# A change to a kernel

A Trainium2 kernel in raw Bass. Each change is traced through the code before it is run; then its result is given, and at the end why.

## The inputs

From the reference program:

~~~python
D_MODEL = 1024
BATCH = 1
SEQ = 1024
DEPTH = 1
CHUNK = 64
N_MEM = 256
QBLK = 128
HEAD_DIM = 64
GROUP_W = D_MODEL // 4
D_MIX = 4 * GROUP_W
DIFF_HEADS = GROUP_W // HEAD_DIM
DIFF_QK = HEAD_DIM // 2
CONV_CH = GROUP_W
CONV_K = 31
SWA_HEADS = GROUP_W // HEAD_DIM
SWA_KV_HEADS = max(1, SWA_HEADS // 2)
SWA_WINDOW = 128
SWA_WINDOW_CHUNKS = SWA_WINDOW // CHUNK
FOX_HEADS = GROUP_W // HEAD_DIM
IN_SIZES = (DIFF_HEADS * 2 * DIFF_QK, DIFF_HEADS * 2 * DIFF_QK, DIFF_HEADS * HEAD_DIM,
            2 * CONV_CH,
            SWA_HEADS * HEAD_DIM, SWA_KV_HEADS * HEAD_DIM, SWA_KV_HEADS * HEAD_DIM,
            FOX_HEADS * HEAD_DIM, FOX_HEADS * HEAD_DIM, FOX_HEADS * HEAD_DIM, FOX_HEADS)
N_IN = sum(IN_SIZES)
X_HEADS = 4
X_HEAD_DIM = D_MODEL // X_HEADS
N_EXPERTS = 64
N_GROUPS = 8
TOPK_GROUPS = 4
TOP_K = 6
D_EXPERT = D_MODEL // 4
N_SHARED = 1
D_SHARED = N_SHARED * D_EXPERT
ROUTED_SCALE = 2.5
EXPERT_BLOCK = 128
DEEPNORM_ALPHA = (2 * DEPTH) ** 0.25
~~~

The reference program's inputs, by name, type and shape:

~~~text
x: float32 [1, 1024, 1024]
mem: float32 [1, 256, 1024]
ln_in_g: float32 [1024]
ln_in_b: float32 [1024]
w_in: float32 [1, 1024, 2564]
diff_lq1: float32 [1, 32]
diff_lk1: float32 [1, 32]
diff_lq2: float32 [1, 32]
diff_lk2: float32 [1, 32]
diff_subln_g: float32 [1, 64]
conv_w: float32 [1, 31, 256]
conv_b: float32 [1, 256]
conv_ln_g: float32 [1, 256]
conv_ln_b: float32 [1, 256]
swa_sink: float32 [1, 4]
fox_fb: float32 [1, 4]
w_out: float32 [1, 1024, 1024]
ln1_g: float32 [1, 1024]
ln1_b: float32 [1, 1024]
xq: float32 [1, 1024, 1024]
xkv: float32 [1, 1024, 2048]
xo: float32 [1, 1024, 1024]
ln2_g: float32 [1, 1024]
ln2_b: float32 [1, 1024]
router_w: float32 [1, 1024, 64]
router_bias: float32 [1, 64]
exp_wg: float32 [1, 64, 1024, 256]
exp_wu: float32 [1, 64, 1024, 256]
exp_wd: float32 [1, 64, 256, 1024]
sh_wg: float32 [1, 1024, 256]
sh_wu: float32 [1, 1024, 256]
sh_wd: float32 [1, 256, 1024]
ln3_g: float32 [1, 1024]
ln3_b: float32 [1, 1024]
~~~

## The kernel

This version passes the check below. Parts that the changes do not touch are left out, as marked.

~~~python
from contextlib import ExitStack
import concourse.bass as bass
from concourse import mybir
F32 = mybir.dt.float32
F32R = mybir.dt.float32r
BF16 = mybir.dt.bfloat16
I32 = mybir.dt.int32
ACT = mybir.ActivationFunctionType
ALU = mybir.AluOpType
AX = mybir.AxisListType
P = 128
S = 1024
D = 1024
NT = S // P
KD = D // P
HALF = 512
CHUNK = 64
N_MEM = 256
CONV_K = 31
PAD = CONV_K - 1
X_HEADS = 4
N_EXP = 64
# ... lines 23 to 41 left out
R_CONVB, R_CLNG, R_CLNB, R_SUBG, R_CONVW = 48, 50, 52, 54, 55
N_ROWS = R_CONVW + 2 * CONV_K
DIFF_STEPS = 2 * NT * 2
FOX_LOG_AT = DIFF_STEPS + 14
U = 1024
# ... lines 47 to 84 left out
def build(nc, ins, out, h_res, h_table, acc):
    STEPS, PLAN = make_plan()
    NS = len(STEPS)
    item_of, n_items = {}, 0
    for kind, what in PLAN:
# ... lines 90 to 105 left out
    ATT_CHUNKS = n_chunks
    CH_LN = {("in", 0): 1, ("in", 1): 1 + KD, ("1", 0): ATT_CHUNKS}
# ... lines 108 to 114 left out
    IT_MEM = ATT_ITEMS
    IT_XQ = IT_MEM + 4
    IT_X = IT_XQ + 8
# ... lines 118 to 123 left out
    IT_ROUTE = IT_X + 16
    IT_SH = IT_ROUTE + 1
    with ExitStack() as ctx:
        def sb(name, shape, dt=F32):
            return ctx.enter_context(nc.sbuf_tensor(name, shape, dt))
        def sem(name):
            return ctx.enter_context(nc.semaphore(name))
        W_SLOT = KD * 260
        N_W = 3
# ... lines 133 to 139 left out
        def placed(name, first, *shape, dt=F32R):
            return nc.alloc_sbuf_tensor_at(name, [P, *shape], dt, offset=arena_at + 4 * first)
        hT = cut(8 * U).rearrange("p (k s) -> p k s", k=KD)
# ... lines 143 to 159 left out
        big_w = qkv1.rearrange("p (k c) -> p k c", k=KD)
# ... lines 161 to 172 left out
        sig = probs_flat.rearrange("p (c s) -> p c s", c=4)
        cols = sb("cols", [P, N_ROWS])
# ... lines 175 to 201 left out
        psum = ctx.enter_context(nc.psum_tensor("psum", [P, 8, 512], F32))
        wide = [psum[:, 2 * n:2 * n + 2, :].rearrange("p a b -> p (a b)") for n in range(2)]
        ptb = [psum[:, 4 + n, :] for n in range(2)]
# ... lines 205 to 210 left out
        w_loaded = [sem(f"w_loaded{n}") for n in range(N_W)]
# ... lines 212 to 221 left out
        wide_full = sem("wide_full")
        wide_read = sem("wide_read")
        pt_full = sem("pt_full")
        pt_copied = sem("pt_copied")
# ... lines 226 to 229 left out
        glu_done = sem("glu_done")
# ... lines 231 to 238 left out
        bigw_loaded = sem("bigw_loaded")
        w_in = ins["w_in"].rearrange("o (k p) n -> p (o k) n", p=P)
        xq = ins["xq"].rearrange("o (k p) n -> p (o k) n", p=P)
        xkv = ins["xkv"].rearrange("o (k p) n -> p (o k) n", p=P)
        def slot_view(n, width):
            return w_ring[:, n, 0:KD * width].rearrange("p (k c) -> p k c", k=KD)
        w_loads = []
        use_of = {}
# ... lines 247 to 277 left out
        for n in range(8):
            all_items[("m", n)] = IT_MEM + n // 2
            all_items[("xq", n)] = IT_XQ + n
# ... lines 281 to 283 left out
        last_item = [max(all_items[u] for u in use_of if use_of[u] == n) for n in range(len(w_loads) - 1)]
        RMS_OF = {}
        n_max = 0
        for s in range(NS):
            for m in range(2 if STEPS[s][1] == "diff" else 1):
                RMS_OF[(s, m)] = n_max
                n_max += 1
        SLOT_OF = {0: 0, 1: 1, 2: 0, 3: 1, 4: 0}
# ... lines 292 to 298 stand in the diff
            w_count.append(per_slot[n % N_W])
        conv_done = sem("conv_done")
        cln_full, cln_stat, cln_std, cln_xn = sem("cln_full"), sem("cln_stat"), sem("cln_std"), sem("cln_xn")
# ... lines 302 to 305 left out
        mix_full, mix_read = sem("mix_full"), sem("mix_read")
        xmax, xprobs_ready = sem("xmax"), sem("xprobs_ready")
        rw_loaded, bias_loaded = sem("rw_loaded"), sem("bias_loaded")
# ... lines 309 to 314 left out
        out_stored = sem("out_stored")
        gu_loaded = [sem(f"gu_loaded{n}") for n in range(2)]
        wd_loaded = [sem(f"wd_loaded{n}") for n in range(2)]
# ... lines 318 to 323 stand in the diff
        y_full, y_ready, scattered = sem("y_full"), sem("y_ready"), sem("scattered")
        moe_setup, moe_step = sem("moe_setup"), sem("moe_step")
        pool_pace, sp_pace, out_scale = sem("pool_pace"), sem("sp_pace"), sem("out_scale")
        out_norm = sem("out_norm")
        rw = misc[:, 0:KD * N_EXP].rearrange("p (k e) -> p k e", k=KD)
        rbias = misc[:, KD * N_EXP:KD * N_EXP + N_EXP]
        logitsT = probs_flat[0:N_EXP, 0:U]
# ... lines 331 to 370 left out
        idx_now = sb("idx_now", [P, 2], I32)
        gate_now = sb("gate_now", [P, 2])
        idx_tmp = sb("idx_tmp", [P, 2, 2])
# ... lines 374 to 379 stand in the diff
        gu_lo = [placed(f"gu_lo{n}", 16 * U + 4 * U * n, KD, 2 * D_EXP) for n in range(2)]
        xgT_hi = placed("xgT_hi", 34 * U, 2, KD, P)
        xgT_lo = placed("xgT_lo", 14 * U, 2, KD, P)
# ... lines 383 to 386 left out
        def bcast(name, n):
            return ins[name].rearrange("(o n) -> o n", o=1).broadcast_to([P, n]) \
                if len(ins[name].shape) == 1 else ins[name].broadcast_to([P, n])
        @block.sync
        def _(sp):
            x_dram = ins["x"].rearrange("b (t p) d -> t p (b d)", p=P)
            res_dram = h_res.rearrange("(t p) d -> t p d", p=P)
# ... lines 394 to 400 stand in the diff
            for r, g, b in ((0, "ln_in_g", "ln_in_b"), (16, "ln1_g", "ln1_b"), (32, "ln2_g", "ln2_b")):
                for row, name in ((r, g), (r + 8, b)):
                    src = ins[name]
# ... lines 404 to 406 left out
            for row, name in ((R_CONVB, "conv_b"), (R_CLNG, "conv_ln_g"), (R_CLNB, "conv_ln_b")):
                param_rows(row, ins[name].rearrange("o (k p) -> (o k) p", p=P))
            for half in range(2):
                sp.dma_start(rows[R_SUBG:R_SUBG + 1, 64 * half:64 * half + 64],
# ... lines 411 to 417 stand in the diff
            sp.dma_start(sink[:, :], bcast("swa_sink", 4)).then_inc(params_loaded, 16)
            sp.dma_start(foxb[:, :], bcast("fox_fb", 4)).then_inc(params_loaded, 16)
            def load_gb(g, b):
# ... lines 421 to 432 left out
            def load_w(n):
                width, parts = w_loads[n]
                if n >= N_W:
                    sp.wait_ge(wide_full, last_item[n - N_W] + 1)
                if n == len(w_loads) - 1:
                    sp.dma_start(w_ring[:, n % N_W, 0:2 * D].rearrange("p (k c) -> p k c", k=2),
                                 ins["sh_wd"].rearrange("o (k p) c -> p (o k) c", p=P)
                                 ).then_inc(w_loaded[n % N_W], 16)
                    return
                for c, m, src in parts:
                    sp.dma_start(slot_view(n % N_W, width)[:, :, c:c + m], src).then_inc(w_loaded[n % N_W], 16)
            for n in range(N_W):
                load_w(n)
            store_residual(0)
            for n in range(N_W, 10):
                load_w(n)
            first4 = STEPS.index((4, "fox", 1, 0, 0))
            sp.wait_ge(pv_done, first4)
            sp.dma_start(big_w, ins["w_out"].rearrange("o (k p) c -> p (o k) c", p=P)).then_inc(bigw_loaded, 16)
            sp.wait_ge(aug_ready, 2)
            load_gb("ln1_g", "ln1_b")
            sp.wait_ge(pv_done, NS)
# ... lines 455 to 457 left out
            sp.wait_ge(rms_done, 2)
            for n in range(2):
# ... lines 460 to 469 stand in the diff
            sp.wait_ge(wide_full, x_item[("xs", 7)] + 1)
            load_residual(2)
# ... lines 472 to 476 left out
            exp_gu = [ins[n].rearrange("o e (k p) f -> (o e) p k f", p=P) for n in ("exp_wg", "exp_wu")]
            exp_d = ins["exp_wd"].rearrange("o e (k p) c -> (o e) p k c", p=P)
            def load_expert(e, slot):
                for n in range(2):
                    sp.dma_start(gu_w[slot][:, :, D_EXP * n:D_EXP * n + D_EXP],
                                 exp_gu[n][bass.ds(e, 1)].rearrange("o p k f -> p (o k) f")
                                 ).then_inc(gu_loaded[slot], 16)
            def load_expert_down(e, slot):
                sp.dma_start(wd_w[slot], exp_d[bass.ds(e, 1)].rearrange("o p k c -> p (o k) c")
                             ).then_inc(wd_loaded[slot], 16)
# ... lines 487 to 523 left out
        def _(pool):
            chain = [0]
            def link(made):
                chain[0] += 1
                made.then_inc(pool_step, 1)
                pool.wait_ge(pool_step, chain[0])
# ... lines 530 to 543 left out
            def residual(ln, staged):
# ... lines 545 to 548 left out
                for t in range(NT):
                    pool.wait_ge(ln_done, NT * ln + t + 1)
                    if staged:
                        if NT * ln + t >= 2:
                            pool.wait_ge(res_stored[t % 2], 16 * ((NT * ln + t) // 2))
                        dst = res_tmp[:, t % 2, :]
                    else:
                        dst = src[:, t, :]
# ... lines 557 to 597 left out
            pool.dma_start(acc[S:S + P, :], y_exp[:, 0, :]).then_inc(scattered, 16)
            pool.wait_ge(scattered, 32)
            pool.wait_ge(h_stored, 16 * NT)
            def gather(slot, wait):
                pool.indirect_dma_start(xg[:, slot, :], None, h_table[:, :],
                                        bass.IndirectOffsetOnAxis(ap=idx_new[:, slot:slot + 1], axis=0)
                                        ).then_inc(gathered[slot], 16)
# ... lines 605 to 633 left out
        def _(pe):
            def transposes(chunk, blocks):
                if chunk >= 2:
                    pe.wait_ge(pt_copied, chunk - 1)
                for dst, src in blocks:
                    mm = nc.tensor.transpose(dst, src, ident[0:src.shape[0], 0:src.shape[0]])
                mm.then_inc(pt_full, 1)
# ... lines 641 to 643 left out
            transposes(0, [(ptb[0][:, 0:N_ROWS], rows[0:N_ROWS, :])])
            def ln_transposes(which, half, done):
                pe.wait_ge(ln_done, done)
                for k in range(KD):
# ... lines 648 to 661 stand in the diff
                                              start=(k == 0), stop=(k == KD - 1))
                return mm
            def projection(what):
# ... lines 665 to 671 stand in the diff
                if what[0] == "v":
                    if what[1] == 0:
                        tiles, n0, n, stride = range(4 * what[2], 4 * what[2] + 4), 0, 256, 256
# ... lines 675 to 678 left out
                    for a, t in enumerate(tiles):
                        for k in range(KD):
                            mm = nc.tensor.matmul(dst[:, a * stride:a * stride + n], hT[:, k, P * t:P * t + P],
                                                  w[:, k, n0:n0 + n], start=(k == 0), stop=(k == KD - 1))
                else:
                    second = what[0] == "g" or (what[0] == "k" and what[1] != 2) or what == ("q", 3)
                    mm = transposed_projection(dst, w, P if second else 0)
                mm.then_inc(wide_full, 1)
            def scores(s):
                group, kind, pair, parity, tile = STEPS[s]
                keys = key_tiles(kind, tile)
                slot = SLOT_OF[group]
                pe.wait_ge(wide_read, GROUP_READY[group] + 1)
                if kind == "fox":
                    pe.wait_ge(aug_ready, group - 2)
                for m in range(2 if kind == "diff" else 1):
                    item = item_of[("s", s, m)]
                    pe.wait_ge(wide_read, item - 1)
                    dst = wide[item % 2]
# ... lines 698 to 710 left out
                    mm = nc.tensor.matmul(dst[:, n - P:n], ident_b[:, :],
                                          (mask_causal if kind == "fox" else mask_chunk)[:, :],
                                          start=False, stop=True)
                    mm.then_inc(wide_full, 1)
# ... lines 715 to 724 left out
            def values(s):
# ... lines 726 to 730 left out
                dst = (obank, sbank)[s // 2 % 2][64 * parity:64 * parity + 64, 0:P]
                vc = 64 * pair if kind == "swa" else P * pair + 64 * parity
                for n, part in enumerate(parts):
                    pe.wait_ge(pt_copied, chunk_of[s] + n + 1)
                    for b, kt in enumerate(part):
                        j = 4 * n + b
                        mm = nc.tensor.matmul(dst, VAL[kind][:, kt, vc:vc + 64], probsT[:, s % 2, j, :],
                                              start=(j == 0), stop=(j == len(keys) - 1))
                mm.then_inc(pv_done, 1)
            def cumulate():
                item = item_of["cum"]
# ... lines 742 to 744 left out
                for half in range(2):
                    last = 4 * half + 3
                    for t in range(last + 1):
                        c0 = max(P * t, HALF * half)
                        n = HALF * (half + 1) - c0
                        src = tri_ones[:, 0:n] if P * t >= HALF * half else tri_ones[:, P:P + n]
                        mm = nc.tensor.matmul(wide[item % 2][:, c0:c0 + n], fstat[:, t, :], src,
# ... lines 752 to 764 left out
            pe.wait_ge(wide_read, ATT_ITEMS)
            pe.wait_ge(conv_done, 2 * CONV_K)
            for h in range(2):
                for n in range(4):
                    for c in range(2):
                        mm = nc.tensor.transpose(wide[h][:, 256 * n + P * c:256 * n + P * c + P],
                                                 zc[:, c, P * (4 * h + n):P * (4 * h + n) + P], ident[:, :])
                mm.then_inc(cln_full, 1)
            for h in range(2):
                pe.wait_ge(cln_xn, h + 1)
                for c in range(2):
                    for n in range(4):
                        mm = nc.tensor.transpose(wide[h][:, HALF * c + P * n:HALF * c + P * n + P],
                                                 cln_x[:, h, n, P * c:P * c + P], ident[:, :])
                mm.then_inc(cln_back, 1)
            for c in range(2):
                pe.wait_ge(sq_ready, c + 1)
                pe.wait_ge(cln_act, c + 1)
                for half in range(2):
                    mm = nc.tensor.matmul(wide[c][:, HALF * half:HALF * half + HALF], blk_ones,
                                          squares[:, c, HALF * half:HALF * half + HALF], start=True, stop=True)
                mm.then_inc(rms_full, 1)
            def output_projection(first, src, tile):
                n = first + tile
                if tile >= 2:
                    pe.wait_ge(mix_read, n - 1)
                for c in range(2):
                    for k in range(KD):
                        mm = nc.tensor.matmul(wide[tile % 2][:, HALF * c:HALF * c + HALF],
# ... lines 794 to 796 left out
                mm.then_inc(mix_full, 1)
            pe.wait_ge(bigw_loaded, 16)
# ... lines 799 to 802 left out
            ln_transposes("1", 0, NT + 4)
# ... lines 804 to 806 left out
            for n in range(4):
                c = CH_MEM + n
                transposes(c, [(ptb[c % 2][:, 256 * a + P * m:256 * a + P * m + P],
                                mem_nat[:, m, P * (2 * n + a):P * (2 * n + a) + P])
                               for a in range(2) for m in range(2)])
# ... lines 812 to 817 stand in the diff
                    pe.wait_ge(wide_read, item - 1)
                for a in range(2):
                    dst = wide[item % 2][:, HALF * (n % 2) + 256 * a:HALF * (n % 2) + 256 * a + 256]
                    for k in range(KD):
                        lhs, rhs = (w[:, k, P * a:P * a + P], memT[:, k, :]) if n < 4 \
                            else (memT[:, k, P * a:P * a + P], w[:, k, :])
# ... lines 824 to 835 stand in the diff
                pe.wait_ge(wide_read, max(item - 1, IT_XQ + 8))
                for n in range(4):
                    for k in range(2):
                        mm = nc.tensor.matmul(wide[item % 2][:, 256 * n:256 * n + 256],
                                              qxT[:, 2 * head + k, P * (4 * half + n):P * (4 * half + n) + P],
                                              kmT[:, 2 * head + k, :], start=(k == 0), stop=(k == 1))
                mm.then_inc(wide_full, 1)
            def x_values(u):
                head = u // 2
                item = x_item[("xo", u)]
# ... lines 846 to 850 left out
                pe.wait_ge(pt_copied, CH_X + 2 * u + 2)
                pe.wait_ge(wide_read, item - 1)
                for a in range(2):
                    for m in range(2):
                        c = 256 * head + P * a
                        mm = nc.tensor.matmul(wide[item % 2][:, HALF * a:HALF * a + HALF], vm[:, m, c:c + P],
                                              xprobsT[:, u % 2, m, :], start=(m == 0), stop=(m == 1))
                mm.then_inc(wide_full, 1)
            for what, u in X_ORDER:
                (x_scores if what == "xs" else x_values)(u)
            pe.wait_ge(bigw_loaded, 32)
            pe.wait_ge(wide_read, IT_X + 16)
            for t in range(5):
                output_projection(NT, yT, t)
# ... lines 865 to 875 stand in the diff
                pe.wait_ge(wide_read, IT_SH + n - 1)
                transposed_projection(wide[(IT_SH + n) % 2], w, P * what[1]).then_inc(wide_full, 1)
                if n == 0:
                    pe.wait_ge(wide_read, IT_ROUTE + 1)
                    c = CH_ROUTE
                    transposes(c, [(ptb[c % 2][:, N_EXP * t:N_EXP * t + N_EXP], logitsT[:, P * t:P * t + P])
# ... lines 882 to 888 left out
            pe.wait_ge(w_loaded[last % N_W], w_count[last])
            wd_sh = w_ring[:, last % N_W, 0:2 * D].rearrange("p (k c) -> p k c", k=2)
            pe.wait_ge(hs_ready, 2)
            pe.wait_ge(wide_read, IT_SH + 4)
            for t in range(NT):
# ... lines 894 to 897 left out
                if t >= 2:
                    pe.wait_ge(mix_read, 2 * NT + t - 1)
                for c in range(2):
                    for k in range(2):
                        mm = nc.tensor.matmul(wide[t % 2][:, HALF * c:HALF * c + HALF],
                                              hs[:, k, P * t:P * t + P], wd_sh[:, k, HALF * c:HALF * c + HALF],
                                              start=(k == 0), stop=(k == 1))
                mm.then_inc(mix_full, 1)
            def frames_of_block(b, count, read):
# ... lines 907 to 909 left out
                for t in range(NT):
                    mm = nc.tensor.matmul(sbank[:, 8 * b:8 * b + 6], onehot[:, b, t, :], slot_cols[:, b, t, :],
                                          start=(t == 0), stop=(t == NT - 1))
                mm.then_inc(idx_full, 1)
            def rows_transposed(b, landed, free):
                pe.wait_ge(gathered[b], landed)
                for n in range(2):
                    if free is not None:
                        pe.wait_ge(xt_copied, free + n)
                    for a in range(4):
                        k = 4 * n + a
                        mm = nc.tensor.transpose(ptb[n][:, P * a:P * a + P], xg[:, b, P * k:P * k + P],
                                                 ident[:, :])
                    mm.then_inc(xt_full, 1)
            pe.wait_ge(table_ready, 1)
            pe.wait_ge(pt_copied, CH_MOE)
            pe.wait_ge(mix_read, 3 * NT)
# ... lines 927 to 930 left out
            with pe.Fori(0, turns) as i:
                for b in range(2):
                    pe.wait_ge(xt_copied, 4 * i + 2 * b + 2)
                    pe.wait_ge(gu_split, 2 * GU_PARTS * i + GU_PARTS * b + GU_PARTS)
                    for k in range(KD):
                        for n, (x, w) in enumerate(((xgT_hi, gu_hi), (xgT_hi, gu_lo), (xgT_lo, gu_hi))):
                            mm = nc.tensor.matmul(wide[0][:, HALF * b:HALF * b + HALF], x[:, b, k, :],
                                                  w[b][:, k, :], start=(k == 0 and n == 0),
                                                  stop=(k == KD - 1 and n == 2))
                    mm.then_inc(gu_full, 1)
# ... lines 941 to 943 left out
                    for k in range(2):
                        mm = nc.tensor.transpose(obank[:, 256 * b + P * k:256 * b + P * k + P],
                                                 h_exp[:, b, P * k:P * k + P], ident[:, :])
                    mm.then_inc(ht_full, 1)
# ... lines 948 to 950 left out
                    for c in range(2):
                        for k in range(2):
                            mm = nc.tensor.matmul(wide[1][:, HALF * c:HALF * c + HALF], hT_exp[:, b, k, :],
                                                  wd_w[b][:, k, HALF * c:HALF * c + HALF],
                                                  start=(k == 0), stop=(k == 1))
                    mm.then_inc(y_full, 1)
        @block.scalar
# ... lines 958 to 965 stand in the diff
            def ln_copy(which, half, k):
# ... lines 967 to 978 stand in the diff
                    ln_root(0, 4 + k // 2)
            for k in range(KD):
                ln_copy("in", 1, k)
            def item_full(item):
                act.wait_ge(wide_full, item + 1)
            def augment(pair, slot):
                for p in range(2):
                    row, at0 = 32 * (2 * pair + p), (64, 0)[p]
                    nc.scalar.copy(Q[slot][at0:at0 + 1, p, :], cumT[row:row + 1, :])
                    last = nc.scalar.mul(K[slot][at0 + 32:at0 + 33, p, :], cumT[row:row + 1, :], -1.0)
                last.then_inc(aug_ready, 1)
            def projected(what):
                item = item_of[what]
# ... lines 992 to 995 left out
                slot = SLOT_OF[group]
# ... lines 997 to 1027 left out
                last.then_inc(wide_read, 1)
                if what == ("k", 5):
                    augment(1, 0)
            def exponentials(s):
# ... lines 1032 to 1037 left out
                for m in range(2 if kind == "diff" else 1):
                    item = item_of[("s", s, m)]
# ... lines 1040 to 1067 left out
            for kind, what in PLAN:
                if kind == "proj":
                    projected(what)
                elif kind == "cum":
                    item_full(item_of[what])
                    nc.scalar.copy(cumT, wide[item_of[what] % 2]).then_inc(wide_read, 1)
                    act.wait_ge(wide_read, item_of[what] + 1)
# ... lines 1075 to 1079 left out
            act.wait_ge(o_read, NS // 2)
# ... lines 1081 to 1094 left out
            for c in range(2):
                act.wait_ge(rms_full, c + 1)
                nc.scalar.activation(root[:, c, :], wide[c], ACT.Ln, bias=LN_EPS).then_inc(rms_log, 1)
# ... lines 1098 to 1106 left out
            for n in range(4):
                c = CH_MEM + n
                chunk_full(c)
                nc.scalar.copy(memT[:, 2 * n:2 * n + 2, :], ptb[c % 2].rearrange("p (k m) -> p k m", k=2)
                               ).then_inc(pt_copied, 1)
            for n in range(4):
                item_full(IT_MEM + n)
                src = wide[(IT_MEM + n) % 2]
                if n < 2:
                    last = nc.scalar.copy(kmT[:, 4 * n:4 * n + 4, :], src.rearrange("p (k m) -> p k m", k=4))
                else:
                    four = src.rearrange("p (r a c) -> p r a c", r=2, a=2)
                    for a in range(2):
# ... lines 1120 to 1131 stand in the diff
                if what == "xs":
                    act.wait_ge(xmax, u + 1)
                    if u >= 2:
# ... lines 1135 to 1139 left out
                    last.then_inc(wide_read, 1)
                else:
# ... lines 1142 to 1144 left out
                    for m in range(2):
                        c = CH_X + 2 * u + m
                        chunk_full(c)
                        nc.scalar.copy(xprobsT[:, u % 2, m, :], ptb[c % 2]).then_inc(pt_copied, 1)
                    item_full(item)
                    k, half = 2 * (u // 2), u % 2
                    nc.scalar.copy(yT[:, k:k + 2, HALF * half:HALF * half + HALF],
                                   src.rearrange("p (a s) -> p a s", a=2)).then_inc(wide_read, 1)
# ... lines 1153 to 1161 left out
            nc.scalar.copy(logitsT, wide[IT_ROUTE % 2][0:N_EXP, :]).then_inc(wide_read, 1)
            chunk_full(CH_ROUTE)
            nc.scalar.activation(rs_scores, ptb[CH_ROUTE % 2].rearrange("p (t e) -> p t e", t=NT),
                                 ACT.Sigmoid).then_inc(pt_copied, 1)
            for m in range(2):
                item_full(IT_SH + 2 * m)
                nc.scalar.activation(hs[:, m, :], wide[(IT_SH + 2 * m) % 2], ACT.Silu).then_inc(wide_read, 1)
# ... lines 1169 to 1171 left out
                nc.scalar.copy(hs_tmp, wide[(IT_SH + 2 * m + 1) % 2]).then_inc(wide_read, 1)
            acc_dram = acc.rearrange("(t p) d -> t p d", p=P)
            for t in range(NT):
                act.wait_ge(mix_read, 2 * NT + t + 1)
                act.dma_start(acc_dram[t], xnorm["2"][:, t, :]).then_inc(acc_stored, 16)
            act.sem_inc(y_ready, 1)
            def copy_rows(b, n, full):
                act.wait_ge(xt_full, full)
                nc.scalar.copy(xgT_hi[:, b, 4 * n:4 * n + 4, :],
                               ptb[n].rearrange("p (k r) -> p k r", k=4)).then_inc(xt_rounded, 1)
# ... lines 1182 to 1192 left out
            with act.Fori(0, turns) as i:
                for b in range(2):
# ... lines 1195 to 1204 left out
                    nc.scalar.copy(y_exp[:, b, :], wide[1]).then_inc(y_ready, 1)
# ... lines 1206 to 1214 left out
        def _(dve):
            chain = [0]
            def link(made):
                chain[0] += 1
                made.then_inc(dve_step, 1)
                dve.wait_ge(dve_step, chain[0])
            def layer_norm_tiles(ln, tile_ready):
                x = xnorm["in" if ln == 0 else str(ln)]
                for t in range(NT + 1):
# ... lines 1224 to 1229 left out
                    if t:
# ... lines 1231 to 1233 left out
                        nc.vector.tensor_scalar(x[:, u, :], x[:, u, :], mv[:, u, 0:1], rstd[:, u:u + 1],
                                                ALU.subtract, ALU.mult).then_inc(ln_done, 1)
            layer_norm_tiles(0, lambda t: dve.wait_ge(x_loaded[t], 16))
            dve.wait_ge(params_loaded, 96)
            for n in range(2):
                last = nc.vector.tensor_tensor_reduce(lamv[:, 2 * n, :], lamv[:, 2 * n, :], lamv[:, 2 * n + 1, :],
                                                      1.0, 0.0, ALU.mult, ALU.add, lam[:, n:n + 1])
            last.then_inc(lam_sum, 1)
            dve.wait_ge(lam_exp, 1)
            link(nc.vector.tensor_tensor(lam[:, 4:5], lam[:, 3:4], lam[:, 2:3], ALU.subtract))
            link(nc.vector.tensor_scalar(lam[:, 5:6], lam[:, 4:5], -LAMBDA_INIT, None, ALU.add))
            neg_lam = lam[:, 5:6]
# ... lines 1246 to 1256 stand in the diff
                if k == 0:
                    dve.wait_ge(glu_done, c + 1)
                    nc.vector.tensor_scalar(zc[:, c, :], z[:, c, 0:S], w, cols[:, R_CONVB + c:R_CONVB + c + 1],
                                            ALU.mult, ALU.add).then_inc(conv_done, 1)
                else:
# ... lines 1262 to 1267 stand in the diff
                for m in range(2 if kind == "diff" else 1):
                    item = item_of[("s", s, m)]
                    dve.wait_ge(wide_full, item + 1)
                    made = nc.vector.tensor_reduce(negm[:, s % 2, m:m + 1], wide[item % 2][:, 0:n], AX.X, ALU.max,
# ... lines 1272 to 1278 left out
            def normalise(s):
# ... lines 1280 to 1284 left out
                dve.wait_ge(wide_read, item_of[("s", s, maps - 1)] + 1)
                if kind == "diff":
# ... lines 1287 to 1289 left out
                    nc.vector.scalar_tensor_tensor(p[:, 0, 0:n], p[:, 0, 0:n], r[:, 0:1], p[:, 1, 0:n],
                                                   ALU.mult, ALU.add).then_inc(probs_ready, 1)
# ... lines 1292 to 1297 left out
                nc.vector.tensor_scalar(p[:, 0, 0:n], p[:, 0, 0:n], r[:, 0:1], None, ALU.mult).then_inc(probs_ready, 1)
# ... lines 1299 to 1304 left out
            def fox_log():
                x = logf[:, 0]
                link(nc.vector.tensor_tensor(x, x, foxb[:, :].unsqueeze(1).broadcast_to([P, NT, 4]), ALU.add))
                nc.vector.scalar_tensor_tensor(logf[:, 1], x, -1.0, x, ALU.mult, ALU.min).then_inc(fox_z, 1)
                dve.wait_ge(res_ready, NT)
                link(nc.vector.memset(fstat, 0.0))
            def fox_log_end():
                dve.wait_ge(fox_l, 1)
                nc.vector.scalar_tensor_tensor(fstat[:, :, 0:P:32], logf[:, 0], 0.0, logf[:, 1],
                                               ALU.min, ALU.subtract).then_inc(fstat_ready, 1)
            for kind, what in PLAN:
                if kind == "scores":
                    if what == FOX_LOG_AT:
                        fox_log()
                    if what:
                        normalise(what - 1)
# ... lines 1321 to 1328 stand in the diff
                    if what % 2 == 0 and what >= 2:
                        output_read(what // 2 - 1)
            output_read(NS // 2 - 1)
# ... lines 1332 to 1336 left out
            for h in range(2):
                dve.wait_ge(cln_full, h + 1)
                for n in range(4):
                    last = nc.vector.bn_stats(stats[:, 4 * h + n, 0, :], wide[h][:, 256 * n:256 * n + 256])
# ... lines 1341 to 1343 left out
            for h in range(2):
                dve.wait_ge(cln_std, h + 1)
                link(nc.vector.reciprocal(rstd[:, 4 * h:4 * h + 4], rstd[:, 4 * h:4 * h + 4]))
                for n in range(4):
                    t = 4 * h + n
                    last = nc.vector.tensor_scalar(cln_x[:, h, n, :], wide[h][:, 256 * n:256 * n + 256],
                                                   mv[:, t, 0:1], rstd[:, t:t + 1], ALU.subtract, ALU.mult)
                last.then_inc(cln_xn, 1)
            for c in range(2):
                dve.wait_ge(rms_root, c + 1)
                nc.vector.scalar_tensor_tensor(yT[:, c, :], yT[:, c, :], subg[:, 0:1], root[:, c, :],
                                               ALU.mult, ALU.mult).then_inc(rms_done, 1)
            def add_products(ln, first):
                def ready(t):
                    n = first + t
                    dve.wait_ge(x_loaded[t], 16 * (ln + 1))
                    dve.wait_ge(mix_full, n + 1)
                    x = xnorm[str(ln)][:, t, :]
                    nc.vector.tensor_tensor(x, x, wide[t % 2], ALU.add).then_inc(mix_read, 1)
# ... lines 1363 to 1368 stand in the diff
                nc.vector.tensor_reduce(xneg[:, u % 2, :], wide[item % 2].rearrange("p (t m) -> p t m", t=4), AX.X,
                                        ALU.max, negate=True).then_inc(xmax, 1)
                dve.wait_ge(wide_read, item + 1)
                link(nc.vector.reciprocal(xsum[:, u % 2, :], xsum[:, u % 2, :]))
                nc.vector.tensor_tensor(xprobs[:, u % 2], xprobs[:, u % 2],
                                        xsum[:, u % 2, :].unsqueeze(2).broadcast_to([P, 4, N_MEM]),
                                        ALU.mult).then_inc(xprobs_ready, 1)
            layer_norm_tiles(2, add_products(2, NT))
            def hidden(m):
                dve.wait_ge(wide_read, IT_SH + 2 * m + 2)
                nc.vector.tensor_tensor(hs[:, m, :], hs[:, m, :], hs_tmp, ALU.mult).then_inc(hs_ready, 1)
            dve.wait_ge(pt_copied, CH_ROUTE + 1)
            nc.vector.memset(rs_choice[:, :, N_EXP:N_EXP + 2], SENTINEL)
# ... lines 1382 to 1440 left out
            while k < N_EXP:
                dst = 3 - src
# ... lines 1443 to 1569 left out
def kernel(**inputs):
# ... lines 1571 to 1574 left out
    arrays, ins = {}, {}
    for name, value in inputs.items():
        a = _np.ascontiguousarray(value)
        arrays[f"in_{name}"] = a
        ins[name] = nc.dram_tensor(f"in_{name}", a.shape, mybir.dt.from_np(a.dtype), kind="ExternalInput").ap()
# ... lines 1580 to 1586 left out
~~~

## The check

Each version is built for the chip and then run in the instruction-level simulator with its race detector on. The run must end, and the outputs must be finite and agree with the reference within bounds. A version can fail by a data race, a semaphore race, a deadlock, NaN or inf, wrong values, a read of memory that it has not written, or a refusal by the build. The simulator fills memory that was never written with NaN and refuses most reads of bytes that still belong to an earlier tile.

## Change 1, to the kernel above

~~~diff
--- before.py
+++ after.py
@@ -292,7 +292,6 @@
         Q_ZEROED = {0: 1, 1: 2, 2: 3, 3: 4, 4: 5}
         Y_CHUNK = {"diff": 0, "swa": 4, "fox": 6}
         VAL = {"diff": V[0], "swa": V[1], "fox": V[0]}
-        assert 2 * CONV_K < NS
         w_count, per_slot = [], [0] * N_W
         for n, (_, parts) in enumerate(w_loads):
             per_slot[n % N_W] += 16 * len(parts)
@@ -318,6 +317,7 @@
         onehot_ready, idx_full, idx_ready = sem("onehot_ready"), sem("idx_full"), sem("idx_ready")
         gathered = [sem(f"gathered{n}") for n in range(2)]
         xt_full, xt_rounded, xt_copied = sem("xt_full"), sem("xt_rounded"), sem("xt_copied")
+        h_split, xw_rounded, xw_split = sem("h_split"), sem("xw_rounded"), sem("xw_split")
         gu_rounded, gu_split = sem("gu_rounded"), sem("gu_split")
         gu_full, silu_done, h_ready = sem("gu_full"), sem("silu_done"), sem("h_ready")
         ht_full, ht_copied = sem("ht_full"), sem("ht_copied")
@@ -374,6 +374,11 @@
         nbias = xneg.rearrange("p n t -> p (n t)")
         exp_w = [r[:, 0:6 * U] for r in (qkv1, yT_flat)]
         wd_w = [r[:, 4 * U:6 * U].rearrange("p (k c) -> p k c", k=2) for r in exp_w]
+        h_raw = placed("h_raw", 8 * U, KD, S, dt=F32)
+        h_hi, h_lo = placed("h_hi", 0, KD, S), placed("h_lo", 8 * U, KD, S)
+        xw_raw = placed("xw_raw", 42 * U + 64 + 640, N_W, W_SLOT, dt=F32)
+        xw_hi, xw_lo = placed("xw_hi", 24 * U, 2, KD, 256), placed("xw_lo", 28 * U, 2, KD, 256)
+        XQ_LOAD = use_of[("xq", 0)]
         GU_AT = (24 * U, 8 * U)
         gu_w = [placed(f"gu_w{n}", GU_AT[n], KD, 2 * D_EXP, dt=F32) for n in range(2)]
         gu_hi = [placed(f"gu_hi{n}", 4 * U * n, KD, 2 * D_EXP) for n in range(2)]
@@ -394,7 +399,7 @@
             table_dram = h_table.rearrange("(t p) d -> t p d", p=P)
             acc_dram = acc.rearrange("(t p) d -> t p d", p=P)
             out_dram = out.rearrange("b (t p) d -> t p (b d)", p=P)
-            for t in range(2):
+            for t in range(4):
                 sp.dma_start(xnorm["in"][:, t, :], x_dram[t]).then_inc(x_loaded[t], 16)
             def param_rows(row, src):
                 sp.dma_start(rows[row:row + src.shape[0], 0:src.shape[1]], src).then_inc(rows_loaded, 16)
@@ -411,7 +416,7 @@
                              ins["diff_subln_g"]).then_inc(rows_loaded, 16)
             for c in range(2):
                 param_rows(R_CONVW + CONV_K * c, ins["conv_w"][0, :, P * c:P * c + P])
-            for t in range(2, NT):
+            for t in range(4, NT):
                 sp.dma_start(xnorm["in"][:, t, :], x_dram[t]).then_inc(x_loaded[t], 16)
             for n, name in enumerate(("diff_lq1", "diff_lk1", "diff_lq2", "diff_lk2")):
                 sp.dma_start(lamv[:, n, :], bcast(name, 32)).then_inc(params_loaded, 16)
@@ -460,10 +465,10 @@
                 sp.dma_start(mem_nat[:, n, :], ins["mem"][0, P * n:P * n + P, :]).then_inc(mem_loaded, 16)
             load_w(12)
             store_residual(1)
-            sp.wait_ge(mix_full, NT)
-            sp.dma_start(big_w, ins["xo"].rearrange("o (k p) c -> p (o k) c", p=P)).then_inc(bigw_loaded, 16)
             for n in range(13, 22):
                 load_w(n)
+            sp.wait_ge(wide_full, IT_XQ + 8)
+            sp.dma_start(big_w, ins["xo"].rearrange("o (k p) c -> p (o k) c", p=P)).then_inc(bigw_loaded, 16)
             load_gb("ln2_g", "ln2_b")
             sp.dma_start(rw[:, :, :], ins["router_w"].rearrange("o (k p) e -> p (o k) e", p=P)).then_inc(rw_loaded, 16)
             sp.dma_start(rbias, bcast("router_bias", N_EXP)).then_inc(rw_loaded, 16)
@@ -648,14 +653,13 @@
                     c = CH_LN[which, half] + k
                     transposes(c, [(ptb[c % 2][:, P * n:P * n + P],
                                     xnorm[which][:, 4 * half + n, P * k:P * k + P]) for n in range(4)])
-            for half in range(2):
-                ln_transposes("in", half, 4 * half + 4)
+            ln_transposes("in", 0, 4)
             def weights(what):
                 load = use_of[what]
                 pe.wait_ge(w_loaded[load % N_W], w_count[load])
                 return slot_view(load % N_W, w_loads[load][0])
-            def transposed_projection(dst, w, c0, m=P):
-                for half in range(2):
+            def transposed_projection(dst, w, c0, m=P, halves=(0, 1)):
+                for half in halves:
                     for k in range(KD):
                         mm = nc.tensor.matmul(dst[0:m, HALF * half:HALF * half + HALF], w[:, k, c0:c0 + m],
                                               hT[:, k, HALF * half:HALF * half + HALF],
@@ -665,7 +669,12 @@
                 item = item_of[what]
                 w = weights(what)
                 if what == ("a", 0):
+                    pe.wait_ge(pt_copied, 1 + KD)
+                    transposed_projection(wide[item % 2], w, 0, halves=(0,))
+                    ln_transposes("in", 1, 8)
                     pe.wait_ge(pt_copied, 1 + LN_CHUNKS)
+                    transposed_projection(wide[item % 2], w, 0, halves=(1,)).then_inc(wide_full, 1)
+                    return
                 if item >= 2:
                     pe.wait_ge(wide_read, item - 1)
                 dst = wide[item % 2]
@@ -812,6 +821,8 @@
             pe.wait_ge(pt_copied, CH_MEM + 4)
             pe.wait_ge(mix_read, NT)
             for n in range(8):
+                if n == 2:
+                    ln_transposes("1", 1, NT + 8)
                 w = weights(("m", n))
                 item = IT_MEM + n // 2
                 if n % 2 == 0:
@@ -824,12 +835,18 @@
                         mm = nc.tensor.matmul(dst, lhs, rhs, start=(k == 0), stop=(k == KD - 1))
                 if n % 2:
                     mm.then_inc(wide_full, 1)
-            ln_transposes("1", 1, NT + 8)
-            pe.wait_ge(pt_copied, CH_LN["1", 1] + KD)
+            pe.wait_ge(h_split, 2 * KD)
             for n in range(8):
-                w = weights(("xq", n))
+                slot, c0 = n // 2 % 2, P * (n % 2)
+                pe.wait_ge(xw_split, n // 2 + 1)
                 pe.wait_ge(wide_read, IT_XQ + n - 1)
-                transposed_projection(wide[(IT_XQ + n) % 2], w, P * (n % 2)).then_inc(wide_full, 1)
+                for half in range(2):
+                    for k in range(KD):
+                        for m, (w, h) in enumerate(((xw_hi, h_hi), (xw_hi, h_lo), (xw_lo, h_hi))):
+                            mm = nc.tensor.matmul(wide[(IT_XQ + n) % 2][:, HALF * half:HALF * half + HALF],
+                                                  w[:, slot, k, c0:c0 + P], h[:, k, HALF * half:HALF * half + HALF],
+                                                  start=(k == 0 and m == 0), stop=(k == KD - 1 and m == 2))
+                mm.then_inc(wide_full, 1)
             def x_scores(u):
                 head, half = u // 2, u % 2
                 item = x_item[("xs", u)]
@@ -865,11 +882,14 @@
             ln_transposes("2", 0, 2 * NT + 4)
             for t in range(5, NT):
                 output_projection(NT, yT, t)
+            pe.wait_ge(pt_copied, CH_LN["2", 0] + KD)
+            pe.wait_ge(mix_read, 2 * NT - 1 + IT_ROUTE % 2)
+            pe.wait_ge(rw_loaded, 32)
+            transposed_projection(wide[IT_ROUTE % 2], rw, 0, N_EXP, halves=(0,))
             ln_transposes("2", 1, 2 * NT + 8)
             pe.wait_ge(pt_copied, CH_LN["2", 1] + KD)
+            transposed_projection(wide[IT_ROUTE % 2], rw, 0, N_EXP, halves=(1,)).then_inc(wide_full, 1)
             pe.wait_ge(mix_read, 2 * NT)
-            pe.wait_ge(rw_loaded, 32)
-            transposed_projection(wide[IT_ROUTE % 2], rw, 0, N_EXP).then_inc(wide_full, 1)
             for n in range(4):
                 what = ("sg", "su")[n % 2], n // 2
                 w = weights(what)
@@ -958,8 +978,6 @@
         def _(act):
             def chunk_full(c):
                 act.wait_ge(pt_full, c + 1)
-            chunk_full(0)
-            nc.scalar.copy(cols[:, :], ptb[0][:, 0:N_ROWS]).then_inc(pt_copied, 1)
             def ln_root(ln, t):
                 act.wait_ge(ln_stat, NT * ln + t + 1)
                 nc.scalar.activation(rstd[:, t:t + 1], mv[:, t, 1:2], ACT.Sqrt, bias=LN_EPS).then_inc(ln_std, 1)
@@ -967,12 +985,16 @@
                 c = CH_LN[which, half] + k
                 r = R_LN[which]
                 chunk_full(c)
-                nc.scalar.activation(hT[:, k, HALF * half:HALF * half + HALF], ptb[c % 2], ACT.Identity,
+                dst = h_raw if which == "1" else hT
+                nc.scalar.activation(dst[:, k, HALF * half:HALF * half + HALF], ptb[c % 2], ACT.Identity,
                                      bias=cols[:, r[1] + k:r[1] + k + 1],
                                      scale=cols[:, r[0] + k:r[0] + k + 1]).then_inc(pt_copied, 1)
+            for t in range(3):
+                ln_root(0, t)
+            chunk_full(0)
+            nc.scalar.copy(cols[:, :], ptb[0][:, 0:N_ROWS]).then_inc(pt_copied, 1)
             act.wait_ge(pt_copied, 1)
-            for t in range(4):
-                ln_root(0, t)
+            ln_root(0, 3)
             for k in range(KD):
                 ln_copy("in", 0, k)
                 if k % 2:
@@ -1120,12 +1142,22 @@
                         last = nc.scalar.copy(vm[:, a, HALF * (n - 2):HALF * (n - 1)]
                                               .rearrange("p (r c) -> p r c", r=2), four[:, :, a, :])
                 last.then_inc(wide_read, 1)
-            for k in range(KD):
-                ln_copy("1", 1, k)
+                if n == 0:
+                    for k in range(KD):
+                        ln_copy("1", 1, k)
+            def round_query_weights(n):
+                load = XQ_LOAD + n
+                act.wait_ge(w_loaded[load % N_W], w_count[load])
+                nc.scalar.copy(xw_hi[:, n % 2], xw_raw[:, load % N_W, 0:2 * U].rearrange("p (k c) -> p k c", k=KD)
+                               ).then_inc(xw_rounded, 1)
+            for n in range(2):
+                round_query_weights(n)
             act.wait_ge(res_ready, 2 * NT)
             for n in range(8):
                 item_full(IT_XQ + n)
                 nc.scalar.mul(qxT[:, n, :], wide[(IT_XQ + n) % 2], 1.0 / 16).then_inc(wide_read, 1)
+                if n in (1, 3):
+                    round_query_weights(2 + n // 2)
             for what, u in X_ORDER:
                 item = x_item[(what, u)]
                 src = wide[item % 2]
@@ -1246,11 +1278,6 @@
             nc.vector.tensor_scalar(nsink[:, :], sink[:, :], -1.0, None, ALU.mult)
             dve.wait_ge(pt_copied, 1)
             link(nc.vector.tensor_scalar(subg[:, :], cols[:, R_SUBG:R_SUBG + 1], 1.0 - LAMBDA_INIT, None, ALU.mult))
-            for c in range(2):
-                link(nc.vector.memset(z[:, c, 0:PAD], 0.0))
-                dve.wait_ge(wide_read, item_of[("g", c)] + 1)
-                nc.vector.tensor_tensor(z[:, c, PAD:PAD + S], z[:, c, PAD:PAD + S], sig[:, c, :],
-                                        ALU.mult).then_inc(glu_done, 1)
             def conv_tap(n):
                 c, k = n // CONV_K, n % CONV_K
                 w = cols[:, R_CONVW + n:R_CONVW + n + 1]
@@ -1262,6 +1289,13 @@
                     dve.wait_ge(conv_done, n)
                     nc.vector.scalar_tensor_tensor(zc[:, c, :], z[:, c, k:k + S], w, zc[:, c, :],
                                                    ALU.mult, ALU.add).then_inc(conv_done, 1)
+            for c in range(2):
+                link(nc.vector.memset(z[:, c, 0:PAD], 0.0))
+                dve.wait_ge(wide_read, item_of[("g", c)] + 1)
+                nc.vector.tensor_tensor(z[:, c, PAD:PAD + S], z[:, c, PAD:PAD + S], sig[:, c, :],
+                                        ALU.mult).then_inc(glu_done, 1)
+                for n in range(CONV_K * c, CONV_K * c + CONV_K):
+                    conv_tap(n)
             def maxima(s):
                 group, kind, pair, parity, tile = STEPS[s]
                 n = P * len(key_tiles(kind, tile))
@@ -1321,8 +1355,6 @@
                     maxima(what)
                     if what == FOX_LOG_AT + 1:
                         fox_log_end()
-                    if what < 2 * CONV_K:
-                        conv_tap(what)
                 elif kind == "turn" and what == NS - 1:
                     normalise(what)
                 elif kind == "values":
@@ -1363,6 +1395,19 @@
                     dve.wait_ge(mix_read, n + 1)
                 return ready
             layer_norm_tiles(1, add_products(1, 0))
+            for half in range(2):
+                for k in range(KD):
+                    cols_h = slice(HALF * half, HALF * half + HALF)
+                    dve.wait_ge(pt_copied, CH_LN["1", half] + k + 1)
+                    link(nc.vector.tensor_copy(h_hi[:, k, cols_h], h_raw[:, k, cols_h]))
+                    nc.vector.tensor_tensor(h_lo[:, k, cols_h], h_raw[:, k, cols_h],
+                                            h_hi[:, k, cols_h].bitcast(F32), ALU.subtract).then_inc(h_split, 1)
+            for n in range(4):
+                load = XQ_LOAD + n
+                dve.wait_ge(xw_rounded, n + 1)
+                nc.vector.tensor_tensor(xw_lo[:, n % 2],
+                                        xw_raw[:, load % N_W, 0:2 * U].rearrange("p (k c) -> p k c", k=KD),
+                                        xw_hi[:, n % 2].bitcast(F32), ALU.subtract).then_inc(xw_split, 1)
             for u in range(8):
                 item = x_item[("xs", u)]
                 dve.wait_ge(wide_full, item + 1)
~~~

### Trace

1. The diff, in order.
- The assert on `2 * CONV_K < NS` goes.
- `h_split`, `xw_rounded` and `xw_split` are new.
- New placed views are `h_raw` and `h_lo` (8U..16U), `h_hi` (0..8U), `xw_hi` (24U..28U), `xw_lo` (28U..32U) and `xw_raw` at 42U+704.
- SP loads four x tiles first.
- SP's xo load moves after `load_w(13..21)` and waits on `wide_full`.
- PE splits ("a",0) into halves around the second layer-norm transposes.
- PE moves `ln_transposes("1", 1)` to m = 2, forms xq from three products, and splits the router projection.
- ACT does three roots before the `cols` copy, sends ln1 to `h_raw`, moves its second half, and rounds weights.
- DVE runs all conv taps before the PLAN loop and splits h and the xq weights.

2. x loads and roots. Each tile keeps its own `x_loaded[t]`, and tiles 0..3 and 4..7 are each loaded once. ACT runs `ln_root(0, 0..2)`, then `chunk_full(0)`. The roots need DVE statistics, which need x and, in DVE's order, earlier roots. DVE reaches its `pt_copied` 1 wait after layer norm 0, which needs roots 3..7. ACT issues root 3 after copying chunk 0, and 4..7 inside the `ln_copy` loop. PE's chunk 0 depends on neither, so nothing circles. The `cols` bias reads still follow `act.wait_ge(pt_copied, 1)`.

3. ("a",0). Half 0 waits `pt_copied` 1+8 = 9, the eight copies into columns 0..511 plus `cols`. It writes the first bank of its wide pair. Transposes 9..16 follow; chunk 9 waits `pt_copied` 8 and chunk 16 waits 15. ACT copies them without needing `wide_full`. Half 1 writes the second bank and alone increments. Does the early return skip a needed `wide_read` wait? The old branch held the wait for all of hT at this item, so it is the first projection and `item >= 2` is false; the PLAN itself is left out.

4. Convolution. For c = 0, DVE waits for the g item, multiplies, increments `glu_done` to 1, then runs taps 0..30. Tap 0 waits `glu_done` 1; tap n waits `conv_done` n. Tap 31 waits `glu_done` 2, and tap 61 waits 61. The old code also waited for both g items before PLAN, so no new dependence on scores appears. Every tap has its predecessor's completion, so the in-place `zc` accumulation is ordered. PE's final count of 62 is met. `zc` is written earlier than before; its placement is left out. It now follows the g item, hence all PE transposes of xnorm.

5. ln1 into `h_raw`. Does the write at 8U destroy a live yT? `GU_AT` and `exp_w` pair 24U with qkv1 and 8U with `yT_flat`, so `h_raw` is yT. Half 0 touches columns 0..511 of each k. Output projection reads columns P*t, so tiles 0..3 read those; their matmuls precede the "1",0 transposes on PE. The Trainium skill's tensor-engine page says matmuls complete in program order, so `pt_full` covers them. Tiles still to run read columns 512 and up, outside half 0. Half 1 is transposed after all eight tiles. This relies on yT having the [8, 1024] layout, which `yT[:, k:k+2, HALF * half:...]` shows.

6. Moved half-1 transposes. Chunk order stays ln1 half 0, four memory chunks, ln1 half 1. PE issues m 0 and 1, increments IT_MEM, then transposes. ACT reads IT_MEM, then copies eight chunks, then reads IT_MEM+1. PE's m = 4 needs `wide_read` IT_MEM+1, already given. The roots for ln1 tiles must lie in the omitted ACT lines before this, since the printed later lines hold none; the old half-1 copy needed them too. No cycle shows.

7. Split of h. DVE waits `CH_LN["1", half] + k + 1`, copies to `h_hi`, and `link` waits for completion. The subtraction then reads `h_raw` and writes `h_lo` at identical addresses, element for element. No offset overlap exists, so no later element is harmed. `h_split` reaches 16 = 2*KD before PE reads. `h_hi` covers old hT, whose PE readers finished before the ln1 transposes. Later ACT writes to yT follow x_values, hence all xq matmuls.

8. xq weights. 8*256 = 2048 = 2U fits the 2080-word slot. Whether 42U+704 is `w_ring`'s base rests on omitted lines; the sum 42U+704+6240 = 49952 words stays inside about 53248. `xw_hi` and `xw_lo` cover 24U..32U, exactly `big_w`'s 8U. w_out was read by matmuls before IT_MEM; ACT rounds after IT_MEM+3, so that is ordered.
- First trips: rounds 0 and 1 fill slots 0 and 1, and DVE raises `xw_split` to 2.
- Middle: after `item_full(IT_XQ + 1)` ACT rounds load 2 into slot 0. PE's items 0 and 1 have finished, and PE had waited for DVE's first subtraction, so both readers are covered. DVE's `xw_lo` slot 0 rewrite follows `xw_rounded` 3.
- Last: n = 3 gives round 3 in slot 1; PE n = 6 waits `xw_split` 4.

9. Can the ring starve that? Ring reuse waits for `last_item[n - N_W] + 1`. The fourth xq load reuses the first's slot after IT_XQ+2 items, which need only split 1. ACT needs it after item 3. The third needs a memory load's slot. ACT and DVE raw reads precede `xw_split`, which precedes the PE item that frees the slot, so the load is ordered behind both readers.

10. xo load. It waits IT_XQ+8, so all reads of `xw_hi` and `xw_lo` are complete. Does SP's removed `mix_full` wait matter? The later count implies it. PE reads xo only after `bigw_loaded` 32. `load_w(21)` waits for an item of the xq series at most, or, if the numbering differs, an earlier one; no load needs xo. The load numbering is omitted, but a passing kernel already ran 13..21 in this sequence, all before x_values; moving xo behind them adds no reverse edge.

11. xq PSUM. Each half starts only at k = 0, m = 0 and stops at k = 7, m = 2, so 24 products accumulate in one bank. The two halves use different banks. `wide_read` IT_XQ+n-1 frees the pair. Operands are all F32R, and the subtractions use `bitcast(F32)` and SBUF only.

12. Router. Half 0 waits eight ln2 copies. The pair with parity 0 was last used by tile 6, giving `mix_read` 15; parity 1 by tile 7, giving 16. `2 * NT - 1 + IT_ROUTE % 2` gives both. Tiles 5..7 are issued before these waits, so DVE and ACT can finish. Half 1 then waits its copies and increments once. IT_SH still waits 16.

13. Weighing. No certain fault is found. The riskiest new access is the second rounding into `xw_hi` slot 0, closed by `item_full(IT_XQ + n)` at n = 1 with PE's `xw_split` wait. Residual risk lies in the hidden placements of `w_ring`, `memT` and `zc`. The forecast is a pass.

Verdict before the run: it passes the check (chance of passing: 79 in 100).

### Result

The version read memory that it had not written, or went out of bounds.

~~~text
RuntimeError: Attempt to read data for sbuf tensor xw_raw_52 (id: 44) accessed memory that's potentially conflicting with
  - arena (line 128, 
~~~

## Trying a fix

The message refuses a read through `xw_raw_52` (id 44), because its bytes conflict with `arena` (line 128); it is cut after that, so later entries are unknown. `load_w` fills the query weights through `slot_view`, a view of `w_ring`, likely cut from `arena`. Nothing ever writes through `xw_raw`, which the change places separately at 42U + 64 + 640 = 43712 words. `round_query_weights` waits for `w_loaded`, then reads `xw_raw`, and DVE's subtraction repeats that read. The semaphores order the load, but the bytes still belong to the tensor that the DMA wrote. The `xw_raw` placement sets this off. Both readers need the writer's own view, seen as F32. `slot_view(load % N_W, 256)` covers the same 8 * 256 = 2U words and needs no guessed offset. `h_raw`, `h_hi`, `h_lo`, `xw_hi` and `xw_lo` are each written under the name they are read by, so they stay.

~~~diff
--- before.py
+++ after.py
@@ -377,5 +377,4 @@
         h_raw = placed("h_raw", 8 * U, KD, S, dt=F32)
         h_hi, h_lo = placed("h_hi", 0, KD, S), placed("h_lo", 8 * U, KD, S)
-        xw_raw = placed("xw_raw", 42 * U + 64 + 640, N_W, W_SLOT, dt=F32)
         xw_hi, xw_lo = placed("xw_hi", 24 * U, 2, KD, 256), placed("xw_lo", 28 * U, 2, KD, 256)
         XQ_LOAD = use_of[("xq", 0)]
@@ -1149,5 +1148,5 @@
                 load = XQ_LOAD + n
                 act.wait_ge(w_loaded[load % N_W], w_count[load])
-                nc.scalar.copy(xw_hi[:, n % 2], xw_raw[:, load % N_W, 0:2 * U].rearrange("p (k c) -> p k c", k=KD)
+                nc.scalar.copy(xw_hi[:, n % 2], slot_view(load % N_W, 256).bitcast(F32)
                                ).then_inc(xw_rounded, 1)
             for n in range(2):
@@ -1407,5 +1406,5 @@
                 dve.wait_ge(xw_rounded, n + 1)
                 nc.vector.tensor_tensor(xw_lo[:, n % 2],
-                                        xw_raw[:, load % N_W, 0:2 * U].rearrange("p (k c) -> p k c", k=KD),
+                                        slot_view(load % N_W, 256).bitcast(F32),
                                         xw_hi[:, n % 2].bitcast(F32), ALU.subtract).then_inc(xw_split, 1)
             for u in range(8):
~~~

Both raw reads now go through the view that the load wrote, so neither the owner of the bytes nor the base of the ring can disagree. `bitcast(F32)` keeps the element size, and no semaphore count or space total changes. The remaining risk is a second fault hidden behind the first, most likely in the `h_raw` and `h_lo` pair on the same bytes, or in the hidden placements around 24U to 32U. A pass is likelier than not. Chance of passing: 77 in 100.

The patched version was refused by the build.

~~~text
DOES NOT COMPILE: (TensorTensor: I-7363)Source Kernel "kernel:"File "kernel.py",line 1407 [INTERNAL_ERROR] [NCC_IBIR228] State buffer allocation failed: total size of tensors that need to be allocated in state buffer to execute I-7363 exceeds state buffer per-partition capacity.
Total accessed bytes per partition: 232584
Tensor details:
arena: 199808 Bytes per Partition and total of: 25575424 Bytes in SB
xw_hi_52: 16384 Bytes per Partition and total of: 2097152 Bytes in SB
xw_lo_53: 16384 Bytes per Partition and total of: 2097152 Bytes in SB
SB partition size: 229376
[cut]
~~~

### A second try, on top of the first

The first try did not mend the version: its new view brought a build refusal, so this output does not show whether the simulator accepts the read. NCC_IBIR228 names a `TensorTensor` at line 1407; its tensors show the query-weight subtraction. The build adds the whole size of every tensor that the instruction touches, overlapping or not: 199808 for `arena`, 16384 for `xw_hi` and 16384 for `xw_lo`. That is 232576, the message reports 232584, and the partition holds 229376. The patched read put `arena` into the sum; the change's two-slot tensors put it over. The read must stay on the ring's view, so the patch shrinks the other two. Joining them would still count 32768 bytes, but one tensor per slot counts 8192 each. The ACT copy, PE's products and the subtraction all need the new indexing. The output is cut after the partition size.

~~~diff
--- before.py
+++ after.py
@@ -377,5 +377,6 @@
         h_raw = placed("h_raw", 8 * U, KD, S, dt=F32)
         h_hi, h_lo = placed("h_hi", 0, KD, S), placed("h_lo", 8 * U, KD, S)
-        xw_hi, xw_lo = placed("xw_hi", 24 * U, 2, KD, 256), placed("xw_lo", 28 * U, 2, KD, 256)
+        xw_hi = [placed(f"xw_hi{n}", 24 * U + 2 * U * n, KD, 256) for n in range(2)]
+        xw_lo = [placed(f"xw_lo{n}", 28 * U + 2 * U * n, KD, 256) for n in range(2)]
         XQ_LOAD = use_of[("xq", 0)]
         GU_AT = (24 * U, 8 * U)
@@ -844,5 +845,5 @@
                         for m, (w, h) in enumerate(((xw_hi, h_hi), (xw_hi, h_lo), (xw_lo, h_hi))):
                             mm = nc.tensor.matmul(wide[(IT_XQ + n) % 2][:, HALF * half:HALF * half + HALF],
-                                                  w[:, slot, k, c0:c0 + P], h[:, k, HALF * half:HALF * half + HALF],
+                                                  w[slot][:, k, c0:c0 + P], h[:, k, HALF * half:HALF * half + HALF],
                                                   start=(k == 0 and m == 0), stop=(k == KD - 1 and m == 2))
                 mm.then_inc(wide_full, 1)
@@ -1148,5 +1149,5 @@
                 load = XQ_LOAD + n
                 act.wait_ge(w_loaded[load % N_W], w_count[load])
-                nc.scalar.copy(xw_hi[:, n % 2], slot_view(load % N_W, 256).bitcast(F32)
+                nc.scalar.copy(xw_hi[n % 2][:, :, :], slot_view(load % N_W, 256).bitcast(F32)
                                ).then_inc(xw_rounded, 1)
             for n in range(2):
@@ -1405,7 +1406,7 @@
                 load = XQ_LOAD + n
                 dve.wait_ge(xw_rounded, n + 1)
-                nc.vector.tensor_tensor(xw_lo[:, n % 2],
+                nc.vector.tensor_tensor(xw_lo[n % 2][:, :, :],
                                         slot_view(load % N_W, 256).bitcast(F32),
-                                        xw_hi[:, n % 2].bitcast(F32), ALU.subtract).then_inc(xw_split, 1)
+                                        xw_hi[n % 2][:, :, :].bitcast(F32), ALU.subtract).then_inc(xw_split, 1)
             for u in range(8):
                 item = x_item[("xs", u)]
~~~

The subtraction now counts 199808 + 8192 + 8192 = 216192 bytes, under 229376, and the ACT copy counts 208000. Every slot keeps its old address, since 2U words is one slot, so no wait or value changes. No other printed new instruction joins `arena` to large placed tensors. What remains open is whether the simulator accepts the ring read and the `h_raw` and `h_lo` overlap. A pass is likelier than not. Chance of passing: 80 in 100.

The patched version passed the check.

The pass confirms that the ring's own view and one tensor per slot suit simulator and build; it was not run on a chip. If the placement met the ring's base, the patch moves the same data in the same order and only quiets the check. "Both readers need the writer's own view" and "must stay on the ring's view" overstate: loading through `xw_raw` would also match owners. The first forecast's "space total" was wrong. The guess about `arena` was borne out.

## Why change 1 failed

The simulator refuses most reads of bytes whose data another tensor owns; the message and the stated check give that rule. Before the change, the printed SP loads and readers of the ring all used views of `w_ring`, most of them through `slot_view`, so the owner matched. The build sets a second limit, read from its refusal: the full sizes of all SBUF tensors that one instruction touches count together, even where they overlap.

On a chip (not run), an SBUF operand is a start address with steps, by the Trainium skill's SBUF page, and carries no tensor name. The load is waited for, so only the checker objects, provided the offset is the ring's base; that base is not printed, so this is likely rather than proved.

The trace in hindsight. Step 8 went wrong. It met `xw_raw` and asked only whether a load fits its slot, "Whether 42U+704 is `w_ring`'s base" and whether the sum stays below 53248 words. It assumed that equal addresses make the loaded bytes readable under the new name, and never asked which instruction writes `xw_raw`.

The contrast was printed: `load_expert` sends its DMA straight to `gu_w[slot]`, a placed view, under that view's own name, while the printed uses of `xw_raw` are all reads.

The space sum holds: 43008 + 704 + 6240 = 49952 words. It leaves out `arena_at`, which `placed` adds, but the build's message gives `arena` 199808 bytes, which is 4 * 49952, so `xw_raw` ends exactly where `arena` ends. That fits a ring cut last from `arena`, and makes it likelier that the patch only quiets the check; the ring's base itself is in left-out lines.

Step 9 correctly orders the raw reads before slot reuse, but ordering does not give the bytes the reader's name. Step 13 looked for residual risk in hidden placements and ranked `xw_hi` the riskiest access, when the risk was the first read of `xw_raw`. The patched version passed with that second rounding still ordered by the same waits.

To carry over. When a change adds a separately allocated tensor over bytes that an existing buffer already receives, find the instruction that writes them under the new name before the first read; for most reads a matching address and a satisfied semaphore do not pass this checker. If no instruction writes under the new name, read through a view of the buffer that the writer uses, or write through the new tensor.
